# A change to a kernel

A Trainium2 kernel in raw Bass. Each change is traced through the code before it is run; then its result is given, and at the end why.

## The inputs

From the reference program:

~~~python
D_MODEL = 1024
BATCH = 1
SEQ = 1024
DEPTH = 1
DEC_BATCH = 8
DEC_SEQ = 16
PAST_LEN = 512
CHUNK = 64
LEFT_CHUNKS = 8
ATT_WINDOW = LEFT_CHUNKS * CHUNK
BAND = (LEFT_CHUNKS + 1) * CHUNK
N_HEADS = 8
HEAD_DIM = 64
D_ATT = N_HEADS * HEAD_DIM
MAX_REL = 128
D_CONV = D_MODEL // 2
CONV_W = 3
N_GROUPS = 4
EXPERTS_PER_GROUP = 8
N_EXPERTS = N_GROUPS * EXPERTS_PER_GROUP
TOP_K = 2
D_EXPERT = 512
MOE_BLOCK = 128
EPS = 1e-6
IN_SIZES = [D_ATT, D_ATT, D_ATT, D_CONV, D_CONV, D_CONV, D_MODEL, D_MODEL]
IN_COLS = sum(IN_SIZES)
IN_SPLITS = [int(i) for i in np.cumsum(IN_SIZES)[:-1]]
kernel_name = 'chunk_stream_hybrid_step'
_drawn_inputs = setup_inputs
def setup_inputs(seed: int = 0) -> dict:
    key = jax.random.key(seed)
    ks = jax.random.split(key, 27)
    nrm = lambda k, shape, s: jax.random.normal(k, shape, jnp.float32) * s
    kv_rows = min(ATT_WINDOW, PAST_LEN)
    return {
        'x_prompt': nrm(ks[0], (BATCH, SEQ, D_MODEL), 1.0),
        'x_sample': nrm(ks[1], (DEC_BATCH, DEC_SEQ, D_MODEL), 1.0),
        'cache_attn_k': nrm(ks[2], (DEPTH, DEC_BATCH, kv_rows, N_HEADS, HEAD_DIM), 1.0),
        'cache_attn_v': nrm(ks[3], (DEPTH, DEC_BATCH, kv_rows, N_HEADS, HEAD_DIM), 1.0),
        'state_conv': nrm(ks[4], (DEPTH, DEC_BATCH, CONV_W - 1, D_CONV), 1.0),
        'c_prompt': nrm(ks[5], (BATCH, D_MODEL), 1.0),
        'c_sample': nrm(ks[6], (DEC_BATCH, D_MODEL), 1.0),
        'w_ada': nrm(ks[7], (DEPTH, D_MODEL, 6 * D_MODEL), 0.5 * D_MODEL ** -0.5),
        'b_ada': nrm(ks[8], (DEPTH, 6 * D_MODEL), 0.02),
        'norm1_g': 1.0 + nrm(ks[9], (DEPTH, D_MODEL), 0.02),
        'norm2_g': 1.0 + nrm(ks[10], (DEPTH, D_MODEL), 0.02),
        'w_in': nrm(ks[11], (DEPTH, D_MODEL, IN_COLS), D_MODEL ** -0.5),
        'rel_bias': nrm(ks[12], (DEPTH, N_HEADS, 2 * MAX_REL + 1), 0.5),
        'conv_w': nrm(ks[13], (DEPTH, CONV_W, D_CONV), CONV_W ** -0.5),
        'conv_b': nrm(ks[14], (DEPTH, D_CONV), 0.02),
        'w_pa': nrm(ks[15], (DEPTH, D_ATT, D_MODEL), D_ATT ** -0.5),
        'w_pb': nrm(ks[16], (DEPTH, D_CONV, D_MODEL), D_CONV ** -0.5),
        'w_o': nrm(ks[17], (DEPTH, D_MODEL, D_MODEL), D_MODEL ** -0.5),
        'w_group': nrm(ks[18], (DEPTH, D_MODEL, N_GROUPS), D_MODEL ** -0.5),
        'b_group': nrm(ks[19], (DEPTH, N_GROUPS), 0.01),
        'w_expert': nrm(ks[20], (DEPTH, D_MODEL, N_EXPERTS), D_MODEL ** -0.5),
        'b_expert': nrm(ks[21], (DEPTH, N_EXPERTS), 0.01),
        'w_e_gate': nrm(ks[22], (DEPTH, N_EXPERTS, D_MODEL, D_EXPERT), D_MODEL ** -0.5),
        'w_e_up': nrm(ks[23], (DEPTH, N_EXPERTS, D_MODEL, D_EXPERT), D_MODEL ** -0.5),
        'w_e_down': nrm(ks[24], (DEPTH, N_EXPERTS, D_EXPERT, D_MODEL), D_EXPERT ** -0.5),
        'final_g': 1.0 + nrm(ks[25], (D_MODEL,), 0.02),
    }
def setup_inputs(seed=0):
    import zlib
    import numpy as np
    out = dict(_drawn_inputs(seed))
    spreads = {}
    factors = {'cache_attn_k': 4.921,
     'cache_attn_v': 3.829,
     'norm2_g': 5.11,
     'rel_bias': 5.226,
     'conv_b': 8.0,
     'b_group': 8.0,
     'b_expert': 8.0,
     'final_g': 2.786}
    for name, (base, spread) in spreads.items():
        noise = np.random.default_rng([zlib.crc32(name.encode()), seed]).standard_normal(out[name].shape)
        drawn = base * np.exp(spread * noise) if base else spread * noise
        out[name] = __import__('jax').numpy.asarray(drawn.astype(out[name].dtype))
    for name, factor in factors.items():
        out[name] = (out[name] * factor).astype(out[name].dtype)
    return out
~~~

## The kernel

This version passes the check below. Parts that the changes do not touch are left out, as marked.

~~~python
from contextlib import ExitStack
import concourse.bass as bass
from concourse import mybir
ALU = mybir.AluOpType
ACT = mybir.ActivationFunctionType
AX = mybir.AxisListType
F32 = mybir.dt.float32
F32R = mybir.dt.float32r
I32 = mybir.dt.int32
P = 128
D = 1024
KT = D // P
NP_TOK, SEQS, DEC = 1024, 8, 16
NS_TOK = SEQS * DEC
T = NP_TOK + NS_TOK
NPT = NP_TOK // P
NT = T // P
H, HD = 8, 64
HP = H // 2
DA = H * HD
CW = 3
PAST = 512
MAXREL = 128
NREL = 2 * MAXREL + 1
BAND = 5 * P
NEG = -1e30
EPS = 1e-6
G, EPG = 4, 8
# ... lines 29 to 35 stand in the diff
TOKCH = [(0, 512), (512, 512), (1024, 128)]
class Link:
    def __init__(self, eng, sem):
        self.eng, self.sem, self.n = eng, sem, 0
    def __call__(self, ins):
        self.n += 1
        ins.then_inc(self.sem, 1)
        self.eng.wait_ge(self.sem, self.n)
def wait(eng, sem, value):
    if isinstance(value, int) and value <= 0:
        return
    eng.wait_ge(sem, value)
def build(nc, x_prompt, x_sample, cache_attn_k, cache_attn_v, state_conv, c_prompt, c_sample,
          w_ada, b_ada, norm1_g, norm2_g, w_in, rel_bias, conv_w, conv_b, w_pa, w_pb, w_o,
          w_group, b_group, w_expert, b_expert, w_e_gate, w_e_up, w_e_down, final_g,
          y_prompt, y_sample, new_k_prompt, new_v_prompt, new_conv_prompt,
          new_k_sample, new_v_sample, new_conv_sample):
    with ExitStack() as ctx:
        base = (nc.sbuf_base + 63) // 64 * 64
        KB = 1024
        CONST, RING, ARENA = 0, 8 * KB + 512, 72 * KB + 512
        def at(name, shape, offset, dt=F32):
            return nc.alloc_sbuf_tensor_at(name, shape, dt, offset=base + int(offset))
# ... lines 59 to 64 left out
        mod_d = dram("mod_d", (SEQS + 1, 6 * D))
# ... lines 66 to 80 left out
        before = small("before", [P, P])
# ... lines 82 to 91 left out
        br = small("br", [P, NLOG])
# ... lines 93 to 95 left out
        wts = small("wts", [P, 2, NT])
# ... lines 97 to 105 left out
        def A(kb):
            return ARENA + kb * KB
# ... lines 108 to 118 left out
        modc = at("modc", [SEQS + 1, 2, 512], A(46))
# ... lines 120 to 122 left out
        scale1 = at("scale1", [P, 2, D], A(106))
        shift1 = at("shift1", [P, 2, D], A(114))
        g1 = at("g1", [P, D], A(122))
        relin = at("relin", [H, NREL], A(76))
        relrow = at("relrow", [H, P - 1 + BAND], A(78))
        bias = at("bias", [P, H, BAND], A(90))
        S = at("S", [P, 2, BAND], A(110))
# ... lines 130 to 132 left out
        kc = at("kc", [P, 2, 4, DA], A(54))
        vc = at("vc", [P, 2, 4, DA], A(70))
        kcT = at("kcT", [P, HP, PAST], A(90))
# ... lines 136 to 141 left out
        qblk = at("qblk", [P, 2, 640], A(110.5))
        v16 = at("v16", [DEC, 2, DA], A(115.5))
        U = at("U", [P, HP, NP_TOK + 2], A(72))
# ... lines 145 to 154 left out
        gate1 = at("gate1", [P, 2, D], A(0))
        scale2 = at("scale2", [P, 2, D], A(8))
        shift2 = at("shift2", [P, 2, D], A(16))
        xr = at("xr", [P, 2, D], A(24))
        g2 = at("g2", [P, D], A(32))
# ... lines 160 to 190 left out
        sg = at("sg", [P, DE], A(96))
        hh = at("hh", [P, DE], A(98))
# ... lines 193 to 200 stand in the diff
        yq = at("yq", [P, D], RING + 36 * KB)
# ... lines 202 to 212 stand in the diff
            picks ranks route_done zeroed zero_out scat table_in routed gathers zrow_ok y_zeroed
# ... lines 214 to 220 stand in the diff
        mlanded = [sem(f"mlanded{i}") for i in range(6)]
        w_in2 = w_in[0].rearrange("(k p) n -> p k n", p=P)
# ... lines 223 to 228 left out
        NADA = 6 * D // 512
        units = [cols(w_ada2, c) for c in range(NADA)]
        UQ, UK, UV, UCC, UCV, UCB = [NADA + i for i in range(6)]
# ... lines 232 to 240 left out
            units.append(cols(w_o2, h))
        NU = len(units)
# ... lines 243 to 254 stand in the diff
            def half_of(j, ex):
                w, k0, kn = ((gate_d, 0, 4), (gate_d, 4, 4), (up_d, 0, 4), (up_d, 4, 4),
                             (down_d, 0, 2), (down_d, 2, 2))[j]
                return (w[:, ex, k0:k0 + kn] if isinstance(ex, int)
                        else w[:, bass.ds(ex, 1), k0:k0 + kn].rearrange("p e k n -> p (e k) n"))
            def place_of(j):
                return mraw[j][:].rearrange("p (k n) -> p k n", k=4 if j < 4 else 2)
            def load_gate_up(e):
                for j in range(4):
                    wait(sp, s["gu_used"], e * 4 + (j - 3))
                    sp.dma_start(place_of(j), half_of(j, e)).then_inc(mlanded[j], 16)
            def load_down(e):
                for j in range(4, 6):
                    wait(sp, s["d_used"], e * 2 + (j - 5))
                    sp.dma_start(place_of(j), half_of(j, e)).then_inc(mlanded[j], 16)
            sp.wait_ge(s["unit_used"], NU)
            for q in range(4):
# ... lines 272 to 284 stand in the diff
                with sp.If(o < n_ov):
                    ex = sp.value_load(eids[0:1, bass.ds(o, 1)], min_val=0, max_val=E - 1)
                    sp.wait_ge(s["o_dn"], o + 1)
                    for j in range(6):
                        sp.dma_start(place_of(j), half_of(j, ex)).then_inc(s["o_w"], 16)
            for t in range(NT):
                sp.wait_ge(s["f_done"], t + 1)
                dst = y_prompt[0, t * P:(t + 1) * P, :] if t < NPT else y_sample.rearrange("s t d -> (s t) d")
                sp.dma_start(dst, yo[:, t % 2, :]).then_inc(s[f"f_out{t % 2}"], 16)
            sp.wait_ge(s["f_out0"], 16 * 5)
            sp.wait_ge(s["f_out1"], 16 * 4)
            sp.wait_ge(s["conv_out"], 32)
            sp.wait_ge(s["kk_out"], 16 * 5)
            sp.wait_ge(s["v_out"], 16 * 2)
        @block.gpsimd
        def _(pool):
# ... lines 301 to 315 stand in the diff
                           ).then_inc(s["badain"], 16)
            link(nc.gpsimd.memset(ident[:], 0.0))
# ... lines 318 to 324 left out
            nc.gpsimd.iota(tokid[:], [[P, NT]], base=0, channel_multiplier=1).then_inc(s["consts"], 1)
            pool.dma_start(relin[:], rel_bias[0]).then_inc(s["rel_in"], 16)
            with nc.allow_non_contiguous_dma("conv taps, channel-major"):
                for j in range(CW):
                    pool.dma_start(convw[:, j, :], conv_w[0, j].rearrange("(m p) -> p m", p=P)
                                   ).then_inc(s["conv_in"], 16)
                pool.dma_start(convw[:, CW, :], conv_b[0].rearrange("(m p) -> p m", p=P)
                               ).then_inc(s["conv_in"], 16)
                pool.dma_start(wr[:, :, 0:G], w_group[0].rearrange("(k p) g -> p k g", p=P)
# ... lines 334 to 347 stand in the diff
                pool.dma_start(xt[:, t % 2, :], src).then_inc(s[f"x_in{t % 2}"], 16)
            pool.wait_ge(s["rel_sb"], 2)
            pool.dma_start(relrow_d, relrow[:].unsqueeze(1).to_broadcast([H, P, P - 1 + BAND])
                           ).then_inc(s["rel_out"], 16)
            pool.wait_ge(s["rel_out"], 16)
            pool.wait_ge(s["n1_h"], NT)
            pool.wait_ge(s["n1_tr"], NT)
            RW = P - 1 + BAND
            for h in range(H):
                pool.dma_start(bias[:, h, :], bass.AP(relrow_d.tensor, h * P * RW + P - 1, [[RW - 1, P], [1, BAND]])
# ... lines 358 to 361 left out
            with pool.Fori(E, NBLK) as b:
                for j in range(D // 256):
                    pool.dma_start(y_rows[:, bass.ds(b, 1), j, :].rearrange("p b c -> p (b c)"), zrow[:]
                                   ).then_inc(s["y_zeroed"], 16)
            for i in range(5):
                pool.wait_ge(s["gev_kout"], i + 1)
                dst = (new_k_prompt[0, 0, i * P:(i + 1) * P].rearrange("t h d -> t (h d)") if i < 4
                       else new_k_sample[0].rearrange("s t h d -> (s t) (h d)"))
                pool.dma_start(dst, kk[:, i % 2, :]).then_inc(s["kk_out"], 16)
# ... lines 371 to 377 left out
            pool.wait_ge(s["s_attc"], HP * NPT)
            pool.wait_ge(s["s_ptc"], H * NPT)
            for h in range(H):
# ... lines 381 to 393 stand in the diff
            pool.wait_ge(s["newc_sb"], 1)
            pool.dma_start(new_conv_sample[0].rearrange("s j c -> (s j) c"), newc[0:16, :]
# ... lines 396 to 406 stand in the diff
                pool.dma_start(xr[:, t % 2, :], src).then_inc(s[f"xr_in{t % 2}"], 16)
                if t >= 1:
# ... lines 409 to 449 left out
            pool.wait_ge(s["routed"], 1)
# ... lines 451 to 453 left out
            with pool.Fori(0, OVF) as o:
                with pool.If(o < n_ov):
                    nc.gpsimd.tensor_copy(idx[:, 0:1], table[:, bass.ds(o + E, 1)]).then_inc(s["o_idx"], 1)
                    pool.wait_ge(s["o_idx"], o + 1)
                    pool.sem_inc(s["gathers"], 1)
                    pool.indirect_dma_start(out=xg[:, 0, :], out_offset=None, in_=h2_d,
                                            in_offset=bass.IndirectOffsetOnAxis(ap=idx[:, 0:1], axis=0)
                                            ).then_inc(s["o_xg"], 16)
                    pool.wait_ge(s["o_out"], (o + 1) * 16)
# ... lines 463 to 470 stand in the diff
                for k, buf in enumerate((ya, yb)):
                    pool.indirect_dma_start(out=buf[:, r, :], out_offset=None, in_=y_d,
                                            in_offset=bass.IndirectOffsetOnAxis(ap=dest[:, k, t:t + 1], axis=0)
# ... lines 474 to 485 stand in the diff
                act.wait_ge(s[f"x_in{r}"], 16 * (t // 2 + 1))
                wait(act, s["n1_tr"], t - 1)
# ... lines 488 to 490 left out
                nc.scalar.activation(sumsq[:, 1, t:t + 1], sumsq[:, 0, t:t + 1], ACT.Sqrt, scale=1.0 / D,
                                     bias=eps[:, 0:1]).then_inc(s["n1_rt"], 1)
            square_root(0)
            for t in range(NT):
                if t + 1 < NT:
                    square_root(t + 1)
                act.wait_ge(s["n1_tr"], t + 1)
# ... lines 498 to 503 stand in the diff
                    for c0, cn in TOKCH:
                        act.wait_ge(s["gemm"], g + 1)
                        src = ps[:, 4 + g % 4, 0:cn]
                        if what == 0:
                            dst = qT[:, m, c0:c0 + cn] if c0 < NP_TOK else qTs[:, m, :]
                            nc.scalar.mul(dst, src, HD ** -0.5).then_inc(s["gev_qk"], 1)
                        else:
                            dst = kT[:, m, c0:c0 + cn] if c0 < NP_TOK else kTs[:, m, :]
                            nc.scalar.copy(dst, src).then_inc(s["gev_qk"], 1)
                        g += 1
            for i in range(5):
# ... lines 515 to 517 left out
                nc.scalar.copy(kk[:, i % 2, :], ps[:, 4 + g % 4, :]).then_inc(s["gev_kout"], 1)
                g += 1
            act.wait_ge(s["rel_out"], 16)
            for t in range(NT):
                act.wait_ge(s["gemm"], g + 1)
                nc.scalar.copy(v[:, t, :], ps[:, 4 + g % 4, :]).then_inc(s["gev_v"], 1)
                g += 1
            NA = H * NPT
            def exp_rows(a):
# ... lines 527 to 529 left out
                nc.scalar.activation(Pr[:, a % 2, c0:BAND], S[:, a % 2, c0:BAND], ACT.Exp,
                                     bias=negmax[:, a:a + 1], accum_out=rowsum[:, a:a + 1]
                                     ).then_inc(s["s_p"], 1)
            def prob_cols(a):
# ... lines 534 to 536 left out
                nc.scalar.copy(PT[:, a % 2, j0:5, :],
                               bank(4, 2)[:, j0 * P:BAND].rearrange("p (j c) -> p j c", c=P)
                               ).then_inc(s["s_ptc"], 1)
            exp_rows(0)
            for a in range(NA):
# ... lines 542 to 555 stand in the diff
                               ).then_inc(s["ks_ptc"], 1)
                nc.scalar.copy(PTs[0:DEC, 4, :], ps[0:DEC, 7, 0:P]).then_inc(s["ks_ptc"], 1)
            g0 = g
            for m in range(HP):
                for c0, cn in TOKCH:
                    act.wait_ge(s["gemm"], g + 1)
                    src = ps[:, 4 + g % 4, 0:cn]
                    dst = (U[:, m, 2 + c0:2 + c0 + cn] if c0 < NP_TOK else Us[:, m, :, 2:])
                    if c0 >= NP_TOK:
                        src = src.rearrange("p (q t) -> p q t", t=DEC)
                    nc.scalar.copy(dst, src).then_inc(s["gev_conv"], 1)
                    g += 1
            for i in range(24):
                cn = TOKCH[i % 3][1]
                for k, sb_ in ((0, sgA), (2, sgB)):
                    act.wait_ge(s["g_ready"], 4 * i + k + 1)
# ... lines 572 to 574 left out
            for t in range(NT):
# ... lines 576 to 583 left out
                nc.scalar.copy(h2T[:], bank(4, 2)).then_inc(s["n2_evac"], 1)
# ... lines 585 to 588 left out
            def weights_high(e, js):
                for j in js:
                    act.wait_ge(mlanded[j], (e + 1) * 16)
                    nc.scalar.copy(mhi[j][:], mraw[j][:]).then_inc(s["gu_hi" if j < 4 else "d_hi"], 1)
            def rows_high(e, r):
                act.wait_ge(s["xg_tr"], e + 1)
                wait(act, s["gu_used"], e * 4 - 4)
                nc.scalar.copy(xTh[:, r, :], bank(0, 2)).then_inc(s["xTh_ok"], 1)
            def silu(e):
                act.wait_ge(s["gu_used"], e * 4 + 2)
                wait(act, s["h_ok"], e)
                nc.scalar.activation(sg[:], bank(2), ACT.Silu).then_inc(s["silu_ok"], 1)
            def hidden_high(e):
                act.wait_ge(s["h_tr"], e + 1)
                wait(act, s["d_used"], e * 2)
                nc.scalar.copy(hhTh[:], bank(4)).then_inc(s["hTh_ok"], 1)
            def result(e, r, stored=None):
                act.wait_ge(s["d_used"], e * 2 + 2)
                wait(act, s[f"y_out{r}"], stored)
                nc.scalar.copy(yy[:, r, :], bank(5, 2)).then_inc(s["y_ok"], 1)
                act.wait_ge(s["y_ok"], e + 1)
                dst = y_d.rearrange("(p b) d -> p b d", b=NBLK)
                dst = dst[:, e, :] if isinstance(e, int) else dst[:, bass.ds(e, 1), :].rearrange("p b d -> p (b d)")
                act.dma_start(dst, yy[:, r, :]).then_inc(s[f"y_out{r}"], 16)
# ... lines 613 to 637 left out
            act.wait_ge(s["routed"], 1)
            act.wait_ge(s["y_zeroed"], 16 * OVF * (D // 256))
            n_ov = act.value_load(eids[0:1, OVF:OVF + 1], min_val=0, max_val=OVF)
            with act.Fori(0, OVF) as o:
                with act.If(o < n_ov):
                    act.wait_ge(s["o_w"], (o + 1) * 96)
                    for j in range(6):
                        nc.scalar.copy(mhi[j][:], mraw[j][:]).then_inc(s["o_whi"], 1)
                    act.wait_ge(s["o_tr"], o + 1)
                    nc.scalar.copy(xTh[:, 0, :], bank(0, 2)).then_inc(s["o_xTh"], 1)
                    act.wait_ge(s["o_g"], o + 1)
                    nc.scalar.activation(sg[:], bank(2), ACT.Silu).then_inc(s["o_s"], 1)
                    act.wait_ge(s["o_ht"], o + 1)
                    nc.scalar.copy(hhTh[:], bank(4)).then_inc(s["o_hTh"], 1)
# ... lines 652 to 658 stand in the diff
                act.wait_ge(s["f_sq"], 2 * t + 2)
                nc.scalar.activation(sumsq[:, 3, t:t + 1], sumsq[:, 2, t:t + 1], ACT.Sqrt, scale=1.0 / D,
                                     bias=eps[:, 0:1]).then_inc(s["f_rt"], 1)
        @block.vector
        def _(dve):
            link = Link(dve, s["link_dve"])
            V = nc.vector
            dve.wait_ge(s["cT_ps"], 1)
# ... lines 667 to 685 stand in the diff
                                            op0=ALU.add, op1=ALU.mult))
            for t in range(NT):
                r, side = t % 2, int(t == NPT)
                dve.wait_ge(s["n1_rt"], t + 1)
                link(V.reciprocal(sumsq[:, 1, t:t + 1], sumsq[:, 1, t:t + 1]))
# ... lines 691 to 696 stand in the diff
            dve.wait_ge(s["bias_ok"], 2)
            NA = H * NPT
            def masked(a):
# ... lines 700 to 703 left out
                link(V.tensor_tensor_reduce(out=S[:, a % 2, c0:BAND], in0=bank(2 * (a % 2), 2)[:, c0:BAND],
                                            in1=bias[:, h, c0:BAND], scale=1.0, scalar=-3e38,
                                            op0=ALU.add, op1=ALU.max, accum_out=rowmax[:, a:a + 1]))
                V.tensor_scalar(negmax[:, a:a + 1], rowmax[:, a:a + 1], -1.0, None, ALU.mult
                                ).then_inc(s["s_sb"], 1)
            def normed(pair):
# ... lines 710 to 713 left out
                V.tensor_tensor(attt[:, pair % 2, :].rearrange("p (h d) -> p h d", h=2),
                                ps[:, 6, 0:P].rearrange("p (h d) -> p h d", h=2),
                                rinv[:, a:a + 2].unsqueeze(2).to_broadcast([P, 2, HD]), ALU.mult
# ... lines 717 to 729 left out
                    att_cols(a // 2 - 1)
            normed(NA // 2 - 1)
# ... lines 732 to 744 stand in the diff
                                            scalar=-3e38, op0=ALU.add, op1=ALU.max,
                                            accum_out=rowmax[:, 64 + q:65 + q]))
                V.tensor_scalar(negmax[:, 64 + q:65 + q], rowmax[:, 64 + q:65 + q], -1.0, None, ALU.mult
                                ).then_inc(s["ks_sb"], 1)
                dve.wait_ge(s["ks_p"], q + 1)
# ... lines 750 to 757 stand in the diff
            g = 12 + 12 + 5 + NT
            link(V.memset(U[:, :, 0:2], 0.0))
            g += 12
            for m in range(HP):
                for n, (c0, cn) in enumerate(TOKCH):
# ... lines 763 to 765 left out
                    dst = (U[:, m, 2 + c0:2 + c0 + cn] if c0 < NP_TOK else Us[:, m, :, 2:])
                    if c0 >= NP_TOK:
                        src = src.rearrange("p (q t) -> p q t", t=DEC)
                    V.tensor_tensor(dst, dst, src, ALU.mult).then_inc(s["cu_done"], 1)
# ... lines 770 to 779 left out
            dve.wait_ge(s["conv_in"], 16 * (CW + 1))
# ... lines 781 to 800 left out
            for i in range(24):
# ... lines 802 to 804 left out
                dve.wait_ge(s["g_ready"], 4 * i + 2)
                dve.wait_ge(s["g_sig"], 2 * i + 1)
                link(V.tensor_tensor(tA[:, 0:cn], sgA[:, i % 2, 0:cn], ps[:, b + 1, 0:cn], ALU.mult))
                dve.wait_ge(s["g_ready"], 4 * i + 4)
# ... lines 809 to 812 left out
            dve.wait_ge(s["mods2"], 16 * (1 + 3 * 9))
# ... lines 814 to 816 left out
            def residual(t):
# ... lines 818 to 821 left out
                V.tensor_tensor(x1[:, t, :], x1[:, t, :], xr[:, r, :], ALU.add).then_inc(s["x1_done"], 1)
            def log_bias(t):
                dve.wait_ge(s["n2_log"], t + 1)
                V.tensor_tensor(logits[:, t, :], ps[:, 6, 0:NLOG], br[:], ALU.add).then_inc(s["n2_lev"], 1)
            dve.wait_ge(s["wr_in"], 64)
            residual(0)
            for t in range(NT):
# ... lines 829 to 837 left out
                V.tensor_tensor(h2[:, r, :], h2[:, r, :], shift2[:, side, :], ALU.add).then_inc(s["n2_h"], 1)
# ... lines 839 to 865 left out
            V.tensor_tensor(lg[:], lgr, b3(gm, G), ALU.subtract).then_inc(s["picks"], 1)
# ... lines 867 to 874 left out
            V.tensor_tensor(picked[:], o1[:], o2[:], ALU.add).then_inc(s["ranks"], 1)
# ... lines 876 to 921 left out
            V.tensor_copy(eids[:], ocmp2[:]).then_inc(s["routed"], 1)
# ... lines 923 to 932 left out
            def hidden(e):
# ... lines 934 to 936 left out
                V.tensor_tensor(hh[:], sg[:], bank(3), ALU.mult).then_inc(s["h_ok"], 1)
# ... lines 938 to 961 left out
            dve.wait_ge(s["routed"], 1)
            n_ov = dve.value_load(eids[0:1, OVF:OVF + 1], min_val=0, max_val=OVF)
            with dve.Fori(0, OVF) as o:
                with dve.If(o < n_ov):
# ... lines 966 to 969 left out
                    rest(xTl[:, 0, :], bank(0, 2), xTh[:, 0, :], s["o_xTl"])
                    dve.wait_ge(s["o_u"], o + 1)
                    dve.wait_ge(s["o_s"], o + 1)
                    V.tensor_tensor(hh[:], sg[:], bank(3), ALU.mult).then_inc(s["o_h"], 1)
                    dve.wait_ge(s["o_hTh"], o + 1)
                    rest(hhTl[:], bank(4), hhTh[:], s["o_hTl"])
                    dve.wait_ge(s["o_dn"], o + 2)
                    V.tensor_copy(yy[:, 0, :], bank(5, 2)).then_inc(s["o_y"], 1)
            dve.wait_ge(s["mods3"], 16 * 10)
# ... lines 979 to 985 stand in the diff
                V.tensor_tensor(x1[:, t, :], x1[:, t, :], ya[:, r, :], ALU.add).then_inc(s["f_sq"], 1)
                dve.wait_ge(s["f_rt"], t + 1)
# ... lines 988 to 990 left out
                V.scalar_tensor_tensor(out=yo[:, r, :], in0=x1[:, t, :], scalar=sumsq[:, 3, t:t + 1],
                                       in1=fg[:], op0=ALU.mult, op1=ALU.mult).then_inc(s["f_done"], 1)
        @block.tensor
        def _(pe):
            mm, tr = nc.tensor.matmul, nc.tensor.transpose
            pe.wait_ge(s["consts"], 1)
            pe.wait_ge(s["c_silu"], 1)
            n = SEQS + 1
            for k in range(KT):
# ... lines 1000 to 1020 stand in the diff
            def group(owner, count):
# ... lines 1022 to 1038 left out
            def release(u):
                pe.wait_ge(s["gemm"], len(owners))
                pe.sem_inc(s["unit_used"], 1)
# ... lines 1042 to 1105 left out
                if a % 2 == 1 and a >= 3:
                    att_t(a // 2 - 1)
# ... lines 1108 to 1147 stand in the diff
            project(UCV, "cu_done", 0)
            pe.wait_ge(s["prev_in"], 16)
            b = group("gev_prev", 1)
            for m in range(HP):
# ... lines 1152 to 1155 left out
            for m in range(HP):
# ... lines 1157 to 1160 left out
            for i in range(24):
# ... lines 1162 to 1170 left out
                for kind, (u, k0, kn, rhs) in enumerate(((ua, 0, KT, hT), (up, 0, 4, qT), (ub, 0, KT, hT),
# ... lines 1172 to 1175 left out
                    last.then_inc(s["g_ready"], 1)
                if i % 12 == 11:
                    pe.wait_ge(s["g_ready"], 4 * (i + 1))
                    pe.sem_inc(s["unit_used"], 3)
# ... lines 1180 to 1189 left out
            pe.wait_ge(s["wr_in"], 64)
# ... lines 1191 to 1206 left out
            pe.sem_inc(s["unit_used"], 2)
            pe.wait_ge(s["ranks"], 1)
            pv = picked[:].rearrange("p t e -> p (t e)")
            mm(ps[:, 0, 0:NT * E], before[:], pv, start=True, stop=True)
            mm(ps[:, 1, 0:NT * E], ones[:], pv, start=True, stop=True).then_inc(s["ranks"], 1)
# ... lines 1212 to 1287 left out
            pe.wait_ge(s["routed"], 1)
# ... lines 1289 to 1327 left out
~~~

## The check

Each version is built for the chip and then run in the instruction-level simulator with its race detector on. The run must end, and the outputs must be finite and agree with the reference within bounds. A version can fail by a data race, a semaphore race, a deadlock, NaN or inf, wrong values, a read of memory that it has not written, or a refusal by the build. The simulator fills memory that was never written with NaN and refuses most reads of bytes that still belong to an earlier tile. The race detector takes semaphore waits and drains, with what follows from them, as order. Queue order serves between TensorE's matmuls and transposes, except in the row-tile case below; on another engine it does not order a compute instruction's write after an earlier compute instruction's read, whatever the distance. It also counts as data races, when nothing orders them, two engines on one PSUM bank and 32-partition quadrant, reads included; two matmuls from different row tiles of one tiling mode into one bank and quadrant; and two Pool instructions in which different Q7 cores both read or both write the same 16 partitions, the cores being counted from each operand's start partition. A wait on an engine's compute instruction covers its earlier compute instructions. Most reads of SBUF or PSUM bytes last written under another tensor's name are refused, padding included.

## Change 1, to the kernel above

~~~diff
--- before.py
+++ after.py
@@ -29,7 +29,7 @@
 E = G * EPG
 DE = 512
 NLOG = G + E
-CAP = 80
+CAP = P
 OVF = (2 * T) // CAP - 1
 NBLK = E + OVF
 SEQROW = SEQS
@@ -193,8 +193,8 @@
         hhTh = at("hhTh", [P, DE], A(100), F32R)
         hhTl = at("hhTl", [P, DE], A(102), F32R)
         yy = at("yy", [P, 2, D], A(104))
-        gate2 = at("gate2", [P, 2, D], RING)
-        fg = at("fg", [P, D], RING + 8 * KB)
+        gate2 = at("gate2", [P, 2, D], A(112))
+        fg = at("fg", [P, D], A(120))
         ya = at("ya", [P, 2, D], RING + 12 * KB)
         yb = at("yb", [P, 2, D], RING + 20 * KB)
         yo = at("yo", [P, 2, D], RING + 28 * KB)
@@ -202,11 +202,11 @@
         ps = psum("ps", [P, 8, 512])
         def bank(b, n=1):
             return ps[:, b:b + n, :].rearrange("p b c -> p (b c)")
-        names = """consts conv_in c_in badain c_silu cT_ps cT_sb unit_used mod_sb mod_out rel_in rel_sb rel_out
+        names = """consts conv_in c_in badain c_silu cT_ps cT_sb unit_used mod_sb mod_out0 mod_out1 rel_in rel_sb rel_out
             mods1 modA x_in0 x_in1 n1_sq n1_rt n1_h n1_tr n1_evac
             gemm gev_qk gev_kout gev_v gev_prev gev_conv kk_out v_out bias_in bias_ok
             s_scores s_sb s_p s_pt s_ptc s_pv s_at s_att s_attc
-            kv_in0 kv_in1 sb_in k_tr k_trc qb ks_sc ks_sb ks_p ks_pn ks_pt ks_ptc ks_pv ks_at v16_in0 v16_in1
+            k_in0 k_in1 v_in0 v_in1 sb_in k_tr k_trc qb ks_sc ks_sb ks_p ks_pn ks_pt ks_ptc ks_pv ks_at v16_in0 v16_in1
             prev_in conv_last conv_tr conv_out newc_sb cu_done
             g_ready g_sig g_done wr_in
             mods2 modB xr_in0 xr_in1 o_done x1_done n2_sq n2_rt n2_h n2_tr n2_evac n2_log n2_lev h2_out0 h2_out1
@@ -214,7 +214,7 @@
             xg_in0 xg_in1 idxc xg_tr xTh_ok xTl_ok gu_hi gu_lo d_hi d_lo gu_used d_used
             silu_ok h_ok h_tr hTh_ok hTl_ok y_ok y_out0 y_out1
             o_w o_whi o_wlo o_idx o_xg o_tr o_xTh o_xTl o_g o_u o_s o_h o_ht o_hTh o_hTl o_dn o_y o_out
-            mods3 ya_in0 ya_in1 f_sq f_rt f_out0 f_out1 f_done
+            mods3 ya_in0 ya_in1 f_w f_sq f_rt f_out0 f_out1 f_done
             link_dve link_act link_pool""".split()
         s = {n: sem(n) for n in names}
         landed = [sem(f"landed{i}") for i in range(4)]
@@ -243,12 +243,33 @@
         def unit_landed(eng, u):
             eng.wait_ge(landed[u % 4], 32 * (u // 4 + 1))
         block = ctx.enter_context(nc.Block())
+        def load_mod(eng, dst, part, signal):
+            eng.dma_start(dst[:, 0, :], bass.AP(mod_d.tensor, SEQROW * 6 * D + part * D, [[0, P], [1, D]])
+                          ).then_inc(signal, 16)
+            for q in range(SEQS):
+                eng.dma_start(dst[q * DEC:(q + 1) * DEC, 1, :],
+                              bass.AP(mod_d.tensor, q * 6 * D + part * D, [[0, DEC], [1, D]])
+                              ).then_inc(signal, 16)
+        def vec_all(eng, dst, vec, n, signal):
+            eng.dma_start(dst, bass.AP(vec.tensor, vec.offset, [[0, P], [1, n]])).then_inc(signal, 16)
         @block.sync
         def _(sp):
             for u, halves in enumerate(units):
+                if u == 8:
+                    for r in range(2):
+                        sp.wait_ge(s[f"mod_out{r}"], 16 * 2)
+                    load_mod(sp, scale1, 1, s["mods1"])
+                    load_mod(sp, shift1, 0, s["mods1"])
                 wait(sp, s["unit_used"], u - 3)
                 for i, src in enumerate(halves):
                     sp.dma_start(ring[u % 4][:, 4 * i:4 * i + 4, :], src).then_inc(landed[u % 4], 16)
+            sp.wait_ge(s["g_ready"], 4 * 24)
+            for r in range(2):
+                sp.wait_ge(s[f"mod_out{r}"], 8 * NADA)
+            load_mod(sp, gate1, 2, s["mods2"])
+            vec_all(sp, g2[:], norm2_g, D, s["mods2"])
+            load_mod(sp, scale2, 4, s["mods2"])
+            load_mod(sp, shift2, 3, s["mods2"])
             gate_d = w_e_gate[0].rearrange("e (k p) n -> p e k n", p=P)
             up_d = w_e_up[0].rearrange("e (k p) n -> p e k n", p=P)
             down_d = w_e_down[0].rearrange("e (k p) n -> p e k n", p=P)
@@ -272,13 +293,15 @@
                 sp.wait_ge(landed[q], 32 * ((NU - 1 - q) // 4 + 1))
             sp.wait_ge(s["n2_h"], NT)
             load_gate_up(0)
+            sp.wait_ge(s["routed"], 1)
             load_gate_up(1)
             load_down(0)
+            vec_all(sp, fg[:], final_g, D, s["mods3"])
+            load_mod(sp, gate2, 5, s["mods3"])
             with sp.Fori(2, E) as e:
                 load_gate_up(e)
                 load_down(e - 1)
             load_down(E - 1)
-            sp.wait_ge(s["routed"], 1)
             sp.wait_ge(s["d_used"], 2 * E)
             n_ov = sp.value_load(eids[0:1, OVF:OVF + 1], min_val=0, max_val=OVF)
             with sp.Fori(0, OVF) as o:
@@ -301,15 +324,6 @@
             link = Link(pool, s["link_pool"])
             def row_all(src):
                 return src.partition_broadcast(P)
-            def load_mod(dst, part, signal):
-                pool.dma_start(dst[:, 0, :], bass.AP(mod_d.tensor, SEQROW * 6 * D + part * D, [[0, P], [1, D]])
-                               ).then_inc(signal, 16)
-                for q in range(SEQS):
-                    pool.dma_start(dst[q * DEC:(q + 1) * DEC, 1, :],
-                                   bass.AP(mod_d.tensor, q * 6 * D + part * D, [[0, DEC], [1, D]])
-                                   ).then_inc(signal, 16)
-            def vec_all(dst, vec, n, signal):
-                pool.dma_start(dst, bass.AP(vec.tensor, vec.offset, [[0, P], [1, n]])).then_inc(signal, 16)
             pool.dma_start(c_sb[0:SEQS, :], c_sample).then_inc(s["c_in"], 16)
             pool.dma_start(c_sb[SEQS:SEQS + 1, :], c_prompt).then_inc(s["c_in"], 16)
             pool.dma_start(bada[:, :], bass.AP(b_ada.tensor, b_ada.offset, [[0, SEQS + 1], [1, 6 * D]])
@@ -334,14 +348,10 @@
                                ).then_inc(s["wr_in"], 16)
                 pool.dma_start(wr[:, :, G:NLOG], w_expert[0].rearrange("(k p) g -> p k g", p=P)
                                ).then_inc(s["wr_in"], 16)
-            vec_all(br[:, 0:G], b_group, G, s["wr_in"])
-            vec_all(br[:, G:NLOG], b_expert, E, s["wr_in"])
-            vec_all(g1[:], norm1_g, D, s["mods1"])
+            vec_all(pool, br[:, 0:G], b_group, G, s["wr_in"])
+            vec_all(pool, br[:, G:NLOG], b_expert, E, s["wr_in"])
             for t in range(2):
                 pool.dma_start(xt[:, t, :], x_prompt[0, t * P:(t + 1) * P, :]).then_inc(s[f"x_in{t}"], 16)
-            pool.wait_ge(s["mod_out"], 16 * 4)
-            load_mod(shift1, 0, s["mods1"])
-            load_mod(scale1, 1, s["mods1"])
             for t in range(2, NT):
                 pool.wait_ge(s["n1_h"], t - 1)
                 src = x_prompt[0, t * P:(t + 1) * P, :] if t < NPT else x_sample.rearrange("s t d -> (s t) d")
@@ -381,13 +391,18 @@
                 pool.dma_start(sbias[h * DEC:(h + 1) * DEC, :],
                                bass.AP(relrow_d.tensor, h * P * RW + P - 1, [[RW - 1, DEC], [1, NK]])
                                ).then_inc(s["sb_in"], 16)
+            def old_keys(q):
+                wait(pool, s["k_tr"], q - 1)
+                pool.dma_start(kc[:, q % 2], cache_attn_k[0, q].rearrange("(c p) h d -> p c (h d)", p=P)
+                               ).then_inc(s[f"k_in{q % 2}"], 16)
+            old_keys(0)
             for q in range(SEQS):
                 r = q % 2
+                if q + 1 < SEQS:
+                    old_keys(q + 1)
                 wait(pool, s["ks_pv"], q - 1)
-                pool.dma_start(kc[:, r], cache_attn_k[0, q].rearrange("(c p) h d -> p c (h d)", p=P)
-                               ).then_inc(s[f"kv_in{r}"], 16)
                 pool.dma_start(vc[:, r], cache_attn_v[0, q].rearrange("(c p) h d -> p c (h d)", p=P)
-                               ).then_inc(s[f"kv_in{r}"], 16)
+                               ).then_inc(s[f"v_in{r}"], 16)
                 pool.dma_start(v16[:, r, :], v[q * DEC:(q + 1) * DEC, NPT, :]).then_inc(s[f"v16_in{r}"], 16)
             pool.wait_ge(s["ks_at"], SEQS)
             pool.dma_start(st_in[:], state_conv[0].rearrange("s j c -> (s j) c")).then_inc(s["prev_in"], 16)
@@ -396,11 +411,6 @@
                            ).then_inc(s["conv_out"], 16)
             pool.dma_start(new_conv_prompt[0, 0], newc[16:18, :]).then_inc(s["conv_out"], 16)
             pool.wait_ge(s["g_ready"], 4 * 24)
-            vec_all(g2[:], norm2_g, D, s["mods2"])
-            pool.wait_ge(s["mod_out"], 16 * NADA)
-            load_mod(gate1, 2, s["mods2"])
-            load_mod(shift2, 3, s["mods2"])
-            load_mod(scale2, 4, s["mods2"])
             for t in range(NT):
                 wait(pool, s["x1_done"], t - 1)
                 src = x_prompt[0, t * P:(t + 1) * P, :] if t < NPT else x_sample.rearrange("s t d -> (s t) d")
@@ -463,8 +473,6 @@
             pool.wait_ge(s["d_used"], 2 * E)
             for r in range(2):
                 pool.wait_ge(s[f"y_out{r}"], 16 * (E // 2))
-            vec_all(fg[:], final_g, D, s["mods3"])
-            load_mod(gate2, 5, s["mods3"])
             for t in range(NT):
                 r = t % 2
                 wait(pool, s["f_done"], t - 1)
@@ -474,12 +482,15 @@
                                             ).then_inc(s[f"ya_in{r}"], 16)
         @block.scalar
         def _(act):
+            vec_all(act, g1[:], norm1_g, D, s["mods1"])
             act.wait_ge(s["c_in"], 32)
             nc.scalar.activation(sc_sb[:], c_sb[:], ACT.Silu).then_inc(s["c_silu"], 1)
-            for u in range(NADA):
+            def modulation_out(u):
                 act.wait_ge(s["mod_sb"], u + 1)
-                act.dma_start(mod_d[:, u * 512:(u + 1) * 512], modc[:, u % 2, :]).then_inc(s["mod_out"], 16)
-                act.wait_ge(s["mod_out"], 16 * (u + 1))
+                act.dma_start(mod_d[:, u * 512:(u + 1) * 512], modc[:, u % 2, :]
+                              ).then_inc(s[f"mod_out{u % 2}"], 16)
+            for u in range(4):
+                modulation_out(u)
             act.wait_ge(s["consts"], 1)
             def square_root(t):
                 r = t % 2
@@ -498,6 +509,10 @@
                 b = 2 * (t % 2)
                 nc.scalar.copy(hT[:, :, t * P:(t + 1) * P], bank(b, 2).rearrange("p (k c) -> p k c", k=KT)
                                ).then_inc(s["n1_evac"], 1)
+                if 4 + t < NADA:
+                    modulation_out(4 + t)
+            for r in range(2):
+                act.wait_ge(s[f"mod_out{r}"], 8 * NADA)
             g = 0
             for what in range(2):
                 for m in range(HP):
@@ -542,14 +557,19 @@
                 if a + 1 < NA:
                     exp_rows(a + 1)
                 prob_cols(a)
-            for q in range(SEQS):
+            def old_keys_half(q):
                 act.wait_ge(s["k_tr"], q + 1)
                 wait(act, s["ks_sc"], q)
-                nc.scalar.copy(kcT[:], bank(0, 4).rearrange("p (m c) -> p m c", m=HP)).then_inc(s["k_trc"], 1)
+                nc.scalar.copy(kcT[:, 0:2, :], bank(0, 2).rearrange("p (m c) -> p m c", m=2)
+                               ).then_inc(s["k_trc"], 1)
+            old_keys_half(0)
+            for q in range(SEQS):
                 act.wait_ge(s["ks_sb"], q + 1)
                 wait(act, s["ks_pn"], q)
                 nc.scalar.activation(Ps[:], Ss[:], ACT.Exp, bias=negmax[:, 64 + q:65 + q],
                                      accum_out=rowsum[:, 64 + q:65 + q]).then_inc(s["ks_p"], 1)
+                if q + 1 < SEQS:
+                    old_keys_half(q + 1)
                 act.wait_ge(s["ks_pt"], q + 1)
                 wait(act, s["ks_pv"], q)
                 nc.scalar.copy(PTs[:, 0:4, :], ps[:, 6, :].rearrange("p (j c) -> p j c", c=P)
@@ -652,7 +672,15 @@
                     act.wait_ge(s["o_y"], o + 1)
                     dst = y_d.rearrange("(p b) d -> p b d", b=NBLK)[:, bass.ds(o + E, 1), :]
                     act.dma_start(dst.rearrange("p b d -> p (b d)"), yy[:, 0, :]).then_inc(s["o_out"], 16)
+            def weigh(t):
+                r = t % 2
+                act.wait_ge(s[f"ya_in{r}"], 32 * (t // 2 + 1))
+                nc.scalar.activation(ya[:, r, :], ya[:, r, :], ACT.Copy, scale=wts[:, 0, t:t + 1]
+                                     ).then_inc(s["f_w"], 1)
+            weigh(0)
             for t in range(NT):
+                if t + 1 < NT:
+                    weigh(t + 1)
                 act.wait_ge(s["f_sq"], 2 * t + 1)
                 nc.scalar.activation(yq[:], x1[:, t, :], ACT.Square, accum_out=sumsq[:, 2, t:t + 1]
                                      ).then_inc(s["f_sq"], 1)
@@ -667,19 +695,19 @@
             V.tensor_copy(cT[:], ps[:, 6, 0:KT * (SEQS + 1)].rearrange("p (k s) -> p k s", k=KT)
                           ).then_inc(s["cT_sb"], 1)
             dve.wait_ge(s["badain"], 16)
-            for u in range(NADA):
+            def modulation(u):
                 dve.wait_ge(s["unit_used"], u + 1)
-                if u >= 2:
-                    dve.wait_ge(s["mod_out"], 16 * (u - 1))
+                wait(dve, s[f"mod_out{u % 2}"], 16 * (u // 2))
                 V.tensor_tensor(modc[:, u % 2, :], ps[0:SEQS + 1, 4 + u % 2, :], bada[:, u * 512:(u + 1) * 512],
                                 ALU.add).then_inc(s["mod_sb"], 1)
-                if u == 3:
-                    dve.wait_ge(s["rel_in"], 16)
-                    link(V.memset(relrow[:, 0:4 * P], 0.0))
-                    V.tensor_scalar(relrow[:, 0:4 * P], relrow[:, 0:4 * P], relin[:, NREL - 1:NREL], None,
-                                    ALU.add).then_inc(s["rel_sb"], 1)
-                    n = P - 1 + BAND - 4 * P
-                    V.tensor_copy(relrow[:, 4 * P:], bass.AP(relin, n, [[NREL, H], [-1, n]])).then_inc(s["rel_sb"], 1)
+            for u in range(4):
+                modulation(u)
+            dve.wait_ge(s["rel_in"], 16)
+            link(V.memset(relrow[:, 0:4 * P], 0.0))
+            V.tensor_scalar(relrow[:, 0:4 * P], relrow[:, 0:4 * P], relin[:, NREL - 1:NREL], None,
+                            ALU.add).then_inc(s["rel_sb"], 1)
+            n = P - 1 + BAND - 4 * P
+            V.tensor_copy(relrow[:, 4 * P:], bass.AP(relin, n, [[NREL, H], [-1, n]])).then_inc(s["rel_sb"], 1)
             dve.wait_ge(s["mods1"], 16 * (1 + 2 * 9))
             for r in range(2):
                 link(V.scalar_tensor_tensor(out=scale1[:, r, :], in0=scale1[:, r, :], scalar=1.0, in1=g1[:],
@@ -691,6 +719,8 @@
                 link(V.scalar_tensor_tensor(out=ht[:, r, :], in0=xt[:, r, :], scalar=sumsq[:, 1, t:t + 1],
                                             in1=scale1[:, side, :], op0=ALU.mult, op1=ALU.mult))
                 V.tensor_tensor(ht[:, r, :], ht[:, r, :], shift1[:, side, :], ALU.add).then_inc(s["n1_h"], 1)
+                if 4 + t < NADA:
+                    modulation(4 + t)
             dve.wait_ge(s["bias_in"], 16 * H)
             V.memset(bias[0:HD, :, BAND - 64:BAND], NEG).then_inc(s["bias_ok"], 1)
             V.memset(bias[HD:P, :, 0:64], NEG).then_inc(s["bias_ok"], 1)
@@ -732,13 +762,22 @@
             att_cols(NA // 2 - 1)
             link(V.memset(qblk[:, :, :], 0.0))
             dve.wait_ge(s["sb_in"], 16 * H)
-            for q in range(SEQS):
-                r = q % 2
+            def queries(q):
                 wait(dve, s["ks_sc"], q - 1)
-                qv = qblk[:, r, :].rearrange("p (a b) -> p a b", b=160)
+                qv = qblk[:, q % 2, :].rearrange("p (a b) -> p a b", b=160)
                 V.tensor_copy(qv[0:HD, 0:HP, 0:DEC], qTs[0:HD, :, q * DEC:(q + 1) * DEC]).then_inc(s["qb"], 1)
                 V.tensor_copy(qv[HD:P, 0:HP, DEC:2 * DEC], qTs[HD:P, :, q * DEC:(q + 1) * DEC]
                               ).then_inc(s["qb"], 1)
+            def old_keys_rest(q):
+                dve.wait_ge(s["k_tr"], q + 1)
+                wait(dve, s["ks_sc"], q)
+                V.tensor_copy(kcT[:, 2:4, :], bank(2, 2).rearrange("p (m c) -> p m c", m=2)
+                              ).then_inc(s["k_trc"], 1)
+            queries(0)
+            old_keys_rest(0)
+            for q in range(SEQS):
+                if q + 1 < SEQS:
+                    queries(q + 1)
                 dve.wait_ge(s["ks_sc"], q + 1)
                 wait(dve, s["ks_p"], q)
                 link(V.tensor_tensor_reduce(out=Ss[:], in0=bank(4, 2)[:, 0:NK], in1=sbias[:], scale=1.0,
@@ -750,8 +789,10 @@
                 wait(dve, s["ks_pt"], q)
                 link(V.reciprocal(rinv[:, 64 + q:65 + q], rowsum[:, 64 + q:65 + q]))
                 V.tensor_scalar(Pn[:], Ps[:], rinv[:, 64 + q:65 + q], None, ALU.mult).then_inc(s["ks_pn"], 1)
+                if q + 1 < SEQS:
+                    old_keys_rest(q + 1)
                 dve.wait_ge(s["ks_pv"], q + 1)
-                pv = ps[:, 5, P:2 * P].rearrange("p (m c) -> p m c", m=HP)
+                pv = ps[:, 7, P:2 * P].rearrange("p (m c) -> p m c", m=HP)
                 cols_ = slice(NP_TOK + q * DEC, NP_TOK + (q + 1) * DEC)
                 link(V.tensor_copy(qT[0:HD, :, cols_], pv[0:HD, :, 0:DEC]))
                 V.tensor_copy(qT[HD:P, :, cols_], pv[HD:P, :, DEC:2 * DEC]).then_inc(s["ks_at"], 1)
@@ -979,7 +1020,7 @@
             for t in range(NT):
                 r, side = t % 2, int(t == NPT)
                 dve.wait_ge(s[f"ya_in{r}"], 32 * (t // 2 + 1))
-                link(V.tensor_scalar(ya[:, r, :], ya[:, r, :], wts[:, 0, t:t + 1], None, ALU.mult))
+                dve.wait_ge(s["f_w"], t + 1)
                 link(V.scalar_tensor_tensor(out=ya[:, r, :], in0=yb[:, r, :], scalar=wts[:, 1, t:t + 1],
                                             in1=ya[:, r, :], op0=ALU.mult, op1=ALU.add))
                 link(V.tensor_tensor(ya[:, r, :], ya[:, r, :], gate2[:, side, :], ALU.mult))
@@ -1000,21 +1041,24 @@
                 last = tr(ps[:, 6, k * n:(k + 1) * n], sc_sb[:, k * P:(k + 1) * P], ident[0:n, 0:n])
             last.then_inc(s["cT_ps"], 1)
             pe.wait_ge(s["cT_sb"], 1)
-            for u in range(NADA):
+            def modulation(u):
                 unit_landed(pe, u)
                 wait(pe, s["mod_sb"], u - 1)
                 for k in range(KT):
                     last = mm(ps[0:n, 4 + u % 2, :], cT[:, k, :], ring[u % 4][:, k, :],
                               start=(k == 0), stop=(k == KT - 1))
                 last.then_inc(s["unit_used"], 1)
+            for u in range(4):
+                modulation(u)
             for t in range(NT):
                 r = t % 2
+                if 4 + t < NADA:
+                    modulation(4 + t)
                 pe.wait_ge(s["n1_h"], t + 1)
                 wait(pe, s["n1_evac"], t - 1)
                 for k in range(KT):
                     last = tr(bank(2 * r, 2)[:, k * P:(k + 1) * P], ht[:, r, k * P:(k + 1) * P], ident[:])
                 last.then_inc(s["n1_tr"], 1)
-            pe.wait_ge(s["n1_evac"], NT)
             pe.wait_ge(s["n1_evac"], NT)
             pe.wait_ge(s["mod_sb"], NADA)
             owners = []
@@ -1108,40 +1152,50 @@
             values(NA - 1)
             att_t(NA // 2 - 1)
             pe.wait_ge(s["s_attc"], HP * NPT)
-            for q in range(SEQS):
+            def old_keys_t(q):
                 r = q % 2
-                pe.wait_ge(s[f"kv_in{r}"], 32 * (q // 2 + 1))
-                wait(pe, s["k_trc"], q)
+                pe.wait_ge(s[f"k_in{r}"], 16 * (q // 2 + 1))
+                wait(pe, s["k_trc"], 2 * q)
                 for m in range(HP):
                     for c in range(4):
                         last = tr(ps[:, m, c * P:(c + 1) * P], kc[:, r, c, m * P:(m + 1) * P], ident[:])
                 last.then_inc(s["k_tr"], 1)
-                pe.wait_ge(s["k_trc"], q + 1)
+            def sample_scores(q):
+                pe.wait_ge(s["k_trc"], 2 * q + 2)
                 pe.wait_ge(s["qb"], 2 * q + 2)
-                wait(pe, s["ks_at"], q)
-                qb = qblk[:, r, 0:512].rearrange("p (m c) -> p m c", m=HP)
+                wait(pe, s["ks_sb"], q)
+                qb = qblk[:, q % 2, 0:512].rearrange("p (m c) -> p m c", m=HP)
                 for m in range(HP):
                     mm(ps[:, 4, :], qb[:, m, :], kcT[:, m, :], start=(m == 0), stop=(m == HP - 1))
                 for m in range(HP):
                     last = mm(ps[:, 5, 0:DEC], qb[:, m, :], kTs[:, m, q * DEC:(q + 1) * DEC],
                               start=(m == 0), stop=(m == HP - 1))
                 last.then_inc(s["ks_sc"], 1)
+            old_keys_t(0)
+            sample_scores(0)
+            for q in range(SEQS):
+                r = q % 2
+                if q + 1 < SEQS:
+                    old_keys_t(q + 1)
                 pe.wait_ge(s["ks_pn"], q + 1)
                 wait(pe, s["ks_ptc"], 2 * q)
+                wait(pe, s["ks_at"], q)
                 for c in range(4):
                     tr(ps[:, 6, c * P:(c + 1) * P], Pn[:, c * P:(c + 1) * P], ident[:])
                 tr(ps[0:DEC, 7, 0:P], Pn[:, PAST:NK], ident[:]).then_inc(s["ks_pt"], 1)
                 pe.wait_ge(s["ks_ptc"], 2 * q + 2)
-                pe.wait_ge(s["ks_sb"], q + 1)
+                pe.wait_ge(s[f"v_in{r}"], 16 * (q // 2 + 1))
                 pe.wait_ge(s[f"v16_in{r}"], 16 * (q // 2 + 1))
                 for m in range(HP):
-                    out = ps[:, 5, P + m * 32:P + (m + 1) * 32]
+                    out = ps[:, 7, P + m * 32:P + (m + 1) * 32]
                     for c in range(4):
                         mm(out, vc[:, r, c, m * P:(m + 1) * P], PTs[:, c, m * 32:(m + 1) * 32],
                            start=(c == 0), stop=False)
                     last = mm(out, v16[:, r, m * P:(m + 1) * P], PTs[0:DEC, 4, m * 32:(m + 1) * 32],
                               start=False, stop=True)
                 last.then_inc(s["ks_pv"], 1)
+                if q + 1 < SEQS:
+                    sample_scores(q + 1)
             pe.wait_ge(s["ks_at"], SEQS)
             g0 = len(owners)
             project(UCC, "gev_conv", 0)
~~~

### Trace

1. The diff in order.
- `CAP` 80 → 128, so `OVF` 27 → 17 and `NBLK` 59 → 49.
- `gate2` moves to A(112), 8 KiB, and `fg` to A(120), 4 KiB.
- Semaphores: `mod_out` is split by slot, `kv_in0` and `kv_in1` are split into keys and values, `f_w` is new.
- SP takes the `scale1`, `shift1`, `gate1`, `g2`, `scale2`, `shift2`, `fg` and `gate2` loads; its `routed` wait moves earlier; ACT loads `g1`.
- Pool prefetches `kc` through `old_keys`.
- ACT, DVE and PE interleave modulation units 4 to 11 with norm tiles 0 to 7.
- Sample attention is software-pipelined: `kcT` is evacuated half by ACT, half by DVE; PV output moves from bank 5 to bank 7.
- ACT scales `ya` in `weigh`.

2. CAP. 2304 // 128 − 1 = 17. An expert receives at most 1152 rows, nine blocks. Overflow blocks number at most sum of floor((n−1)/128) over nonempty experts, so 17 suffices. `Fori(E, NBLK)` gives 17 × 4 DMAs; ACT waits `16 * OVF * (D // 256)`, the same. The `(p b)` layout writes 128 partitions per block, so CAP = 128 fits. The routing arithmetic is left out.

3. Can `mod_out0` be met early by a mix of DMAs? DMA u+2 on one slot is issued only after `mod_sb` u+3, and DVE `modulation(u+2)` first waits `16 * ((u+2) // 2)`, which is DMA u landed. One DMA per semaphore is in flight. SP at u = 8 waits 32 on each: units 0 to 3, columns 0 to 2047, exactly parts 0 and 1. Later both wait 8 × 12 = 96, six DMAs each.

4. Does SP's wait at u = 8 starve modulation? Units 4 to 7 need `unit_used` 1 to 4, which PE's first four calls give, and those need units 0 to 3 only. DVE then needs `mods1` = 304: `g1` 16, plus 2 × 9 × 16. At t = 0 PE runs `modulation(4)` (unit 4 landed, `mod_sb` ≥ 3) and then waits `n1_h` 1. DVE gives `n1_h` 1 before its own `modulation(4)`. At t = 2 DVE's `modulation(6)` wants `mod_out0` 48; ACT issued DMA 4 after evacuating tile 0. At t = 7 unit 11 closes the list. No cycle.

5. PSUM there: modulation uses banks 4 and 5, transposes 0 to 3, disjoint. PE's overwrite of bank 4 + u%2 waits `mod_sb` u−1. PE then waits `n1_evac` 9 and `mod_sb` 12 before projections; ACT waits both `mod_out` at 96, so any projection output laid over `modc` at A(46) comes after its reads. `bada`, `ht` and `hT` addresses are left out; `xt`, `scale1` and `shift1` were already loaded during modulation in the passing version.

6. `mods2`: does `gate1` at A(0) land on live data? SP waits `g_ready` 96, the condition Pool used, after issuing all units; those matmuls need only loaded units. Count 1 + 27 DMAs matches. SP's later `unit_used` NU wait needs `mods2`, which is issued before it.

7. `gate2` at A(112) ends where `fg` begins, and `yy` at A(104) ends at A(112). Old tenants `S`, `qblk`, `v16`, `scale1`, `g1` belong to finished phases. Could `h2` staging or routing scratch be there? SP passes `routed` and then `load_gate_up(1)`, whose waits require `gu_used` 1 to 4, meaning expert 0's rows were gathered from `h2_d`. That follows routing and the row stores. Expert tensors in the left-out declarations cannot be checked. `mods3` totals 10 × 16, as DVE waits. The earlier `routed` wait cannot block, since expert 0's use needs routing anyway.

8. Keys. `old_keys(q)` waits `k_tr` q−1, so the slot's previous keys (q−2) are transposed. PE waits `k_in` 16 × (q//2 + 1), and the next increment on that slot is gated by `k_tr`. Values keep the `ks_pv` gate, and PE now waits `v_in` before PV.

9. `k_trc` has two incrementers: could ACT's half q+1 stand in for DVE's half q? ACT's half q+1 needs `k_tr` q+2, and PE posts that only after `k_trc` ≥ 2q+2. Both halves of q are in, so the count is exact. ACT reads banks 0 and 1, DVE 2 and 3. Each writer of `kcT` waits `ks_sc` for the previous scores. DVE's writes over old `bias` bytes follow `k_tr` from a PE that waited `s_attc`, posted after DVE's bias reads.

10. Bank 4/5: `sample_scores(q)` waits `ks_sb` q, posted after the linked reduce. The dropped `ks_at` wait belonged to PV in bank 5. Bank 7 for q = 0: PE transposes, ACT copies (`ks_ptc` 2), PE writes PV, DVE reads at `ks_pv` 1 and posts `ks_at` 1; for q = 1 PE waits `ks_at` 1 before the transpose. ACT and DVE never overlap in bank 7. Its four PV groups run one after another; each `start` clears bits, not data, as the Trainium skill's PSUM page states, so finished groups keep their sums.

11. Cycle test, middle trip q = 3. PE: `old_keys_t(4)` (`k_trc` 8), `ks_pn` 4, transposes, `ks_ptc` 8, PV, scores(4) (`k_trc` 10, `qb` 10, `ks_sb` 4). DVE posts `ks_pn` 4 before `old_keys_rest(4)`; ACT posts `ks_p` 4 before `old_keys_half(4)`. Both halves need `k_tr` 5, already issued by PE. Pool's `old_keys(4)` needs `k_tr` 3. At q = 7 the prefetches are guarded. `queries(q+1)` waits `ks_sc` q, which frees slot (q+1)%2.

12. `weigh(t)` waits `ya_in` for both gathers; DVE waits `f_w` t+1 before rewriting `ya`. Pool refills the slot after `f_done`, which follows both. `weigh(t+1)` before `f_sq` of t needs only `f_done` t. A [P,1] scale is an operand ACTIVATE accepts, in fp32. ACT's `routed` wait and later DVE waits cover `wts`.

13. Forecast: no printed line opens a race, hang or wrong count. The riskiest new access is PV in bank 7, closed by `wait(pe, s["ks_at"], q)` and `ks_ptc`; the remaining doubt is the unseen layout around A(112) and the norm tiles. A pass is expected.

Verdict before the run: it passes the check (chance of passing: 83 in 100).

### Result

The version passed the check.

## Why change 1 passed

A near version failed with a data race:

~~~text
RaceCondition: Single-core race (core 0)
WRITE(qT_92) without proper synchronization with prior op READ(modc_102) that updates mod_out0 to 96, but this WRITE only waited on mod_out0 >= 80. The prior op is SDMA packets on HWDGE queue of Activation (qActDynamicHW) engines 0,1,2,3,4,5,6,7,8 (#11 on engine 0).
Prior Instruction I-962 : ACT DMACopy wait:S[mod_sb]>=11 out=[dt.float32@mod_d_set+5120:[[6144, 9], [1, 512]]] in=[dt.float32@modc_102_set:[[1024, 9], [1, 512]]] queue=qActDynamicHW mode=Copy oob_is_err=True cce_op=AluOpType.bypass single_packet=False ant_dge_precooked=True  update:S[mod_out0]+=16
[cut]
~~~

From that version to this one:

~~~diff
--- before.py
+++ after.py
@@ -512,4 +512,6 @@
                 if 4 + t < NADA:
                     modulation_out(4 + t)
+            for r in range(2):
+                act.wait_ge(s[f"mod_out{r}"], 8 * NADA)
             g = 0
             for what in range(2):
~~~

The fragile place is `modc`, whose bytes the message shows are later written under the name `qT`; `qT`'s address is not printed. The passing kernel had ACT wait `act.wait_ge(s["mod_out"], 16 * (u + 1))` after every `modc` DMA. The change removes that wait, so DMAs can still be reading `modc` when ACT moves on. The new loop `act.wait_ge(s[f"mod_out{r}"], 8 * NADA)` replaces it: 8 × 12 = 96 on each slot, six DMAs of 16 each, before ACT's projection copies.

The near version lacks only those two lines. Its message names the slot 0 DMA at `mod_d` offset 5120, which is 10 × 512, so unit 10, the sixth on `mod_out0` and the one that brings it to 96. The `qT` write was ordered only after 80, the value that DVE's `modulation(10)` waits for (16 × 5). PE's `mod_sb` 12 shows that DVE filled `modc`, not that the DMA finished reading it. The write is likely ACT's `nc.scalar.mul(dst, src, HD ** -0.5)`; the message does not name its instruction.

The rule is the checker's, which takes semaphore waits as order. The Trainium skill's DMA page agrees: only the full increment means a DMA is done. Slot 1 needs the same wait if a later tensor also covers its half of `modc`; the message shows only slot 0, and `qT`'s address is not printed.

On a chip. No chip run of this version is shown, and a pass in the simulator leaves that open.

The trace in hindsight. Step 5 decided it: "ACT waits both `mod_out` at 96, so any projection output laid over `modc` at A(46) comes after its reads". The near version's run confirms that overlap and that wait. Step 13 ranked bank 7 as the riskiest access; the evidence shows `modc` was a real one, but the step states no false fact. Step 5 left the addresses of `bada`, `ht` and `hT` open, step 7 the undeclared tensors near A(112), and step 9 relied on who posts `s_attc`, which stands in left-out lines; step 12 relied on an unprinted writer of `wts`. The pass settles these doubts for the simulator.

To carry over. When a wait after each DMA is removed so that DMAs can overlap other work, find every later writer of the DMA's source bytes, under any tensor name, and check that it is ordered after the completion of every DMA that reads the bytes it writes, not merely after the producer that filled the buffer.
